# A change to a kernel

A Trainium2 kernel in raw Bass. Each change is traced through the code before it is run; then its result is given, and at the end why.

## The inputs

From the reference program:

~~~python
D_MODEL = 1024
BATCH = 1
SEQ = 256
DEPTH = 2
HEAD_DIM = 64
Q_BLOCK = 128
ROPE_THETA = 10000.0
NORM_EPS = 1e-6
A_HEADS = 8
A_KV_HEADS = 2
IDX_HEADS = 4
IDX_DIM = 64
DSA_TOPK = 256
B_HEADS = 8
B_KV_HEADS = 2
SWA_WINDOW = 128
C_HEADS = 8
C_KV_HEADS = 2
CMP_STRIDE = 16
CMP_LEN = 2 * CMP_STRIDE
CMP_HIDDEN = 128
SLC_BLOCK = 64
SLC_TOPN = 16
NSA_WINDOW = 512
D_HEADS = 8
Q_LORA = 256
KV_LORA = 128
NOPE_DIM = 64
ROPE_DIM = 32
V_DIM = 64
N_EVEN = (DEPTH + 1) // 2
N_ODD = DEPTH // 2
AB_SPLITS = (A_HEADS * HEAD_DIM, A_KV_HEADS * HEAD_DIM, A_KV_HEADS * HEAD_DIM, IDX_HEADS * IDX_DIM, IDX_DIM, IDX_HEADS, A_HEADS * HEAD_DIM, B_HEADS * HEAD_DIM, B_KV_HEADS * HEAD_DIM, B_KV_HEADS * HEAD_DIM, B_HEADS * HEAD_DIM)
AB_COLS = sum(AB_SPLITS)
AB_WIDTH = (A_HEADS + B_HEADS) * HEAD_DIM
CD_SPLITS = (C_HEADS * HEAD_DIM,) + (C_KV_HEADS * HEAD_DIM,) * 6 + (C_HEADS * 3, C_HEADS * HEAD_DIM, Q_LORA, KV_LORA, ROPE_DIM, D_HEADS * V_DIM)
DEPTH_2 = 1
N_MOD = 6
def setup_inputs(seed=0):
    out = dict(first_inputs(seed))
    for name, value in second_inputs(seed + 1).items():
        if name != "x":
            out[name + "_2"] = value
    return out
def setup_inputs(seed=0):
    import zlib
    import numpy as np
    out = dict(_drawn_inputs(seed))
    spreads = {}
    factors = {'a_qk_norm': 8.0,
     'a_kidx_norm': 3.982,
     'b_qk_norm': 8.0,
     'b_sinks': 64.0,
     'cd_norm': 4.69,
     'c_q_norm': 8.0,
     'c_k_norm': 8.0,
     'c_cmp_pe': 4.367,
     'd_q_lat_norm': 8.0,
     'd_kv_lat_norm': 7.853,
     'd_nope_norm': 8.0,
     'd_rope_norm': 8.0,
     'norm1_g_2': 40.739,
     'lambda_q1_2': 8.0,
     'lambda_k1_2': 8.0,
     'lambda_q2_2': 3.318,
     'lambda_k2_2': 8.0,
     'subln_g_2': 200.0,
     'pool_scale_2': 4.389,
     'norm2_g_2': 24.718,
     'b_router_group_2': 44.443,
     'b_router_expert_2': 48.363,
     'final_g_2': 25.505}
    for name, (base, spread) in spreads.items():
        noise = np.random.default_rng([zlib.crc32(name.encode()), seed]).standard_normal(out[name].shape)
        drawn = base * np.exp(spread * noise) if base else spread * noise
        out[name] = jnp.asarray(drawn.astype(out[name].dtype))
    for name, factor in factors.items():
        out[name] = (out[name] * factor).astype(out[name].dtype)
    return out
~~~

## The kernel

This version passes the check below. Parts that the changes do not touch are left out, as marked.

~~~python
import math
from contextlib import ExitStack
import numpy as np
import concourse.bass as bass
from concourse import mybir
P = 128
D = 1024
SEQ = 256
NT = SEQ // P
KD = D // P
HD = 64
NEG = -1.0e30
# ... lines 13 to 23 left out
AB_ORDER = [*((f"qa{h}", 64 * h, 64) for h in PAIRS), *((f"qb{h}", 1604 + 64 * h, 64) for h in PAIRS),
# ... lines 25 to 27 left out
CD_ORDER = [*((f"qc{h}", 64 * h, 64) for h in PAIRS), ("ks", 768, 128), ("kw", 1024, 128), ("kr", 2200, 32),
# ... lines 29 to 38 left out
AB, AB_N = columns(AB_ORDER)
CD, CD_N = columns(CD_ORDER)
CONST_SIZES = [("ident", P), ("cos64", NT * 64), ("sin64", NT * 64), ("cos32", NT * 32), ("sin32", NT * 32),
               ("ccos", 64), ("csin", 64), ("cosE", NT * 16), ("sinE", NT * 16), ("causal", P), ("band", P),
               ("cmpmask", NT * 16), ("rank", 8), ("fold", 64), ("before", P), ("iota", CAP)]
SMALL_SIZES = [("ab_col", KD), ("cd_col", KD), ("qlat_col", 2), ("kvlat_col", 1), ("gain_ab", 5 * 64),
# ... lines 45 to 53 left out
CO, CO_N = offsets(CONST_SIZES)
SM, SM_N = offsets(SMALL_SIZES)
# ... lines 56 to 60 left out
U0 = [0, 8, 16, 20, 24]
def build(nc, x, ab_w, ab_out_w, cd_w, cmp_w1, cmp_w2, uq_w, ukv_w, cd_out_w, ada_w, ada_b, in_w, pool_mt, pool_w,
          router_w, out_w, norm_rows, gate_w, up_w, down_w, consts, smalls, out):
    F32, BF16, U8 = mybir.dt.float32, mybir.dt.bfloat16, mybir.dt.uint8
    ALU, ACT, AX = mybir.AluOpType, mybir.ActivationFunctionType, mybir.AxisListType
    ctx = ExitStack()
    with ctx:
# ... lines 68 to 84 left out
        def upto(name, n):
            return sem(name), before_stage.get(name, 0) + n
        def sem(name):
            name = stage_of.get(name, name)
            if name not in made:
                made[name] = ctx.enter_context(nc.semaphore("s_" + name))
            return made[name]
        ring = [sb(f"ring{i}", [P, SLOT]) for i in range(SLOTS)]
        X = sb("X", [P, NT, D])
        hT = sb("hT", [P, KD, SEQ])
        Y = sb("Y", [P, NT, AB_N])
        MOD = sb("MOD", [P, 6, D])
        QT = sb("QT", [P, 16, SEQ])
        PB = sb("PB", [P, 2, 1024])
        PTB = sb("PTB", [P, 2, 2, 512])
        C = sb("C", [P, CO_N])
        SMB = sb("SMB", [P, SM_N])
# ... lines 102 to 105 left out
        st = sb("st", [P, 64])
        st2 = sb("st2", [P, 64])
        rs = sb("rs", [P, 64])
# ... lines 109 to 127 left out
        bank = [ctx.enter_context(nc.psum_tensor(f"bank{i}", [P, 512], F32)) for i in range(8)]
# ... lines 129 to 132 left out
        def const(name, rows=P):
            a, n = CO[name]
            return C[0:rows, a:a + n]
        def small(name, rows=P):
            a, n = SM[name]
            return SMB[0:rows, a:a + n]
        ident = const("ident")
        scrA = PB[:, :, :].rearrange("p a n -> p (a n)")
        scrB = PTB[:, :, :, :].rearrange("p a b n -> p (a b n)")
        Dq = hT[:, :, :].rearrange("p k n -> p (k n)")[:, 0:1536].rearrange("p (t n) -> p t n", t=NT)
# ... lines 143 to 146 left out
        hid, sig = [QT[:, 4 * i:4 * i + 4, :] for i in range(2)]
        ada_p = QT[:, 13:15, :]
# ... lines 149 to 154 stand in the diff
        HG = qt_flat[:, 1536:1792]
        SEL = part(1792, 256, NT)
        SW = part(2048, 256, NT)
        SWT = part(2304, 256, NT)
        YE = qt_flat[:, 2560:3584]
        ones = qt_flat[:, 3584:3712]
# ... lines 161 to 163 left out
        def add_cols(tag, w, total, k=KD):
            for c in range(-(-total // 512)):
                n = min(512, total - 512 * c)
                chunks.append((f"{tag}{c}", [(0, k * n, k, rows(w, k)[:, :, 512 * c:512 * c + n])],
                               (f"{tag}_mm", 2 * c + 2)))
        def add_ada(lo, hi):
            for c in range(lo, hi):
                chunks.append((f"ada{c}", [(0, SLOT, KD, rows(ada_w, KD)[:, :, 512 * c:512 * c + 512])],
                               ("ada_mm", c + 1)))
        add_cols("abin", ab_w, AB_N)
# ... lines 174 to 198 left out
        Dsq = weights("scratch")[:, 0:2560].rearrange("p (t n) -> p t n", t=NT)
        Drope = [weights("scratch")[:, 2560 + 256 * i:2816 + 256 * i] for i in range(2)]
        def arrived(eng, name):
            i = index[name]
# ... lines 203 to 208 stand in the diff
            if isinstance(e, int) and e == 2 and j == 0:
                halves = [PB[:, :, :].rearrange("p a n -> p (a n)"), PTB[:, :, :, :].rearrange("p a b n -> p (a b n)")]
# ... lines 211 to 213 left out
            n = SLOT // (KD if j < 2 else FC)
# ... lines 215 to 224 left out
        def score_of(u, h):
            kind, g, t = ALL_UNITS[u]
            K = SEQ if (t or kind == "E") else P
            b = 2 * (u % 2)
            if K == P:
                return bank[b][:, h * P:(h + 1) * P]
# ... lines 231 to 242 stand in the diff
                for off, n, k, src in parts:
                    dst = ring[i % SLOTS][:, off:off + n].rearrange("p (k n) -> p k n", k=k)
                    sp.dma_start(dst, src).then_inc(sem(f"slot{i % SLOTS}"), 16)
                if name == "abin5":
                    sp.dma_start(mod_flat[:, 0:3584], ada_b[:, 0:3584]).then_inc(sem("ld_b"), 16)
                    sp.dma_start(RW[:, :, :], router_w.rearrange("(p k) n -> p k n", k=KD)).then_inc(sem("ld_r"), 16)
                if name == "win3":
                    sp.wait_ge(*upto("pv", U0[3]))
                    sp.dma_start(mod_flat[:, 3584:6144], ada_b[:, 3584:6144]).then_inc(sem("ld_b"), 16)
            srcs = [lambda e: gate_w[bass.ds(e, 1), :, :].rearrange("e (p k) f -> p (e k) f", k=KD),
                    lambda e: up_w[bass.ds(e, 1), :, :].rearrange("e (p k) f -> p (e k) f", k=KD),
                    lambda e: down_w[bass.ds(e, 1), :, :].rearrange("e (p c) n -> p (e c) n", c=FC)]
            def load_expert(j, e):
                k = KD if j % 3 < 2 else FC
                sp.dma_start(ring[eslot(j)][:, :].rearrange("p (k n) -> p k n", k=k), srcs[j % 3](e))\
                  .then_inc(sem(f"slot{eslot(j)}"), 16)
            for j in range(6):
                if j == 4:
                    sp.wait_ge(*upto("pT", U0[4]))
                    sp.wait_ge(*upto("pv", U0[4]))
# ... lines 263 to 267 left out
                sp.wait_ge(*upto(s, n))
                load_expert(j, j // 3)
            sp.wait_ge(*upto("moe_xn", NT))
            sp.dma_start(mod_flat[:, D:5 * D].rearrange("p (k n) -> p k n", k=KD), srcs[1](2)).then_inc(sem("ahead1"), 16)
# ... lines 272 to 288 left out
            def gathered_free(j, e):
                sp.wait_ge(*upto(("g_gate", "g_gu", "g_down")[j % 3], e + 1))
            def dense_free(j, e):
                if j % 3 < 2:
                    sp.wait_ge(*upto("gu_mm", e * FC + FC))
                else:
                    sp.wait_ge(*upto("down_mm", e + 1))
            sp.wait_ge(*upto("flag", 1))
            crowded = sp.value_load(crowd[0:1, 0:1], min_val=0, max_val=1)
            with sp.If(crowded == 0):
                load_pairs(gathered_free)
            with sp.Else():
                load_pairs(dense_free)
            for t in range(NT):
# ... lines 303 to 309 stand in the diff
        ROOT = {r[0]: i + 1 for i, r in enumerate(ROOTS)}
        @block.gpsimd
        def _(pool):
            pool.memset(mhalf[:, :], -0.5).then_inc(sem("half"), 1)
            pool.wait_ge(*upto("half", 1))
            for n, (name, a, k) in enumerate(ROOTS):
                r = N_CMP if name == "kc" else P
                pool.wait_ge(*upto("ms", n + 1))
                pool.tensor_tensor(rs[0:r, a:a + k], st2[0:r, a:a + k], mhalf[0:r, a:a + k], ALU.pow)\
                    .then_inc(sem("root"), 1)
        @block.scalar
        def _(act):
            def sumsq(src, dst, name, scratch):
                act.activation(scratch, src, ACT.Square, accum_out=dst).then_inc(sem(name), 1)
            def turned_rows(tag, t, col=None):
                act.wait_ge(*upto(tag + "_T", 2 * t + 1))
                ts = slice(t * P, (t + 1) * P)
                if col is None:
                    act.activation(hT[:, 0:4, ts], bank[4 + 2 * t][:, :].rearrange("p (k n) -> p k n", k=4), ACT.Copy)\
                       .then_inc(sem(tag + "_Ta"), 1)
                    return
                a = SM[col][0]
                for k in range(4):
                    ins = act.activation(hT[:, k, ts], bank[4 + 2 * t][:, k * P:(k + 1) * P], ACT.Copy,
                                         scale=SMB[:, a + k:a + k + 1])
                ins.then_inc(sem(tag + "_Ta"), 1)
            def evac_cols(tag, total, own=None):
                for c in range(-(-total // 512)):
                    n = min(512, total - 512 * c)
                    act.wait_ge(*upto(tag + "_mm", 2 * c + 1))
                    act.activation(Y[:, 0, 512 * c:512 * c + n], bank[(2 * c) % 4][:, 0:n], ACT.Copy)\
                       .then_inc(sem(tag + "_Pa"), 1)
                    if own is not None and c >= own:
                        act.wait_ge(*upto(tag + "_Pv", c))
                        act.wait_ge(*upto(tag + "_mm", 2 * c + 2))
                        act.activation(Y[:, 1, 512 * c:512 * c + n], bank[(2 * c + 1) % 4][:, 0:n], ACT.Copy)\
                           .then_inc(sem(tag + "_Pv"), 1)
                    yield c
# ... lines 348 to 350 left out
            def exp_unit(u):
                kind, g, t = ALL_UNITS[u]
                K = SEQ if (t or kind == "E") else P
# ... lines 354 to 363 left out
            def evac_PT(u):
                if ALL_UNITS[u][2] == 0 and ALL_UNITS[u][0] != "E":
# ... lines 366 to 370 left out
            def attention(part, ada=lambda u: (), after=lambda u: None):
                lo, hi = U0[part], U0[part + 1]
# ... lines 373 to 380 left out
                        exp_unit(u + 2)
                    after(u)
# ... lines 383 to 399 stand in the diff
                act.activation(z, z, ACT.Silu).then_inc(sem("ab_z"), 1)
            for j in range(0, 7, 2):
                act.wait_ge(*upto("abq_T", j + 1))
# ... lines 403 to 408 stand in the diff
            for t in range(NT):
                act.wait_ge(*upto("about_x", 3 + t))
# ... lines 411 to 422 stand in the diff
                act.activation(z, z, ACT.Silu).then_inc(sem("cd_z"), 1)
# ... lines 424 to 439 left out
            act.activation(kcv[0:N_CMP, 2, :], kcv[0:N_CMP, 0, :], ACT.Square).then_inc(sem("kc_sq"), 1)
# ... lines 441 to 459 left out
            for t in range(NT):
                act.activation(Dsq[:, t, 0:768], Dq[:, t, :], ACT.Square).then_inc(sem("d_sq"), 1)
# ... lines 462 to 484 left out
            def heads_squared(t):
                act.wait_ge(*upto("post", U0[3] + 2 * t + 2))
# ... lines 487 to 501 left out
            def silu_gates(e, first=False):
                for c in range(FC):
# ... lines 504 to 506 left out
                    act.activation(sig[:, c, :], bank[c][:, 0:SEQ], ACT.Silu).then_inc(sem("hid_e"), 1)
# ... lines 508 to 552 left out
        def _(v):
            count = {}
            def go(ins, name):
                ins.then_inc(sem(name), 1)
                count[name] = count.get(name, 0) + 1
            def link(ins, name="dve"):
                go(ins, name)
                v.wait_ge(*upto(name, count[name]))
            roots = [0]
            def means(k, scale, rws=P, a=0):
                go(v.tensor_scalar(st2[0:rws, a:a + k], st[0:rws, a:a + k], scale, EPS, ALU.mult, ALU.add), "ms")
            def rooted():
                roots[0] += 1
                v.wait_ge(*upto("root", roots[0]))
            def root(k, scale, rws=P):
                means(k, scale, rws)
                rooted()
            def turned_rows(tag, t, col=None):
                v.wait_ge(*upto(tag + "_T", 2 * t + 2))
                dst = hT[:, 4:8, t * P:(t + 1) * P]
                src = bank[5 + 2 * t][:, :].rearrange("p (k n) -> p k n", k=4)
                if col is None:
                    go(v.tensor_copy(dst, src), tag + "_Tv")
# ... lines 576 to 583 stand in the diff
            def scale_x(name, t, rows_=None):
                v.wait_ge(*upto(name + "_ss", t + 1))
                means(1, 1.0 / D, a=t)
                rooted()
                if rows_ is None:
                    go(v.tensor_scalar(Y[:, t, 0:D], X[:, t, :], rs[:, t:t + 1], None, ALU.mult), name + "_xn")
                else:
                    link(v.scalar_tensor_tensor(out=Y[:, t, 0:D], in0=X[:, t, :], scalar=rs[:, t:t + 1],
                                                in1=MOD[:, rows_[0], :], op0=ALU.mult, op1=ALU.mult))
                    go(v.tensor_tensor(Y[:, t, 0:D], Y[:, t, 0:D], MOD[:, rows_[1], :], ALU.add), name + "_xn")
            def add_x(tag, j, gate=None):
# ... lines 595 to 597 left out
                src = bank[j % 4][:, :]
                if gate is not None:
                    link(v.tensor_tensor(tmp[:, :], src, MOD[:, gate, cols], ALU.mult))
                    src = tmp[:, :]
                link(v.tensor_tensor(X[:, t, cols], X[:, t, cols], src, ALU.add), tag + "_x")
# ... lines 603 to 610 left out
            def heads(ap, n, d=HD):
                return ap.rearrange("p (h d) -> p h d", h=n)
            def bc_heads(ap, n, d=HD, rws=P):
                return ap.unsqueeze(1).to_broadcast([rws, n, d])
            def bc_dim(ap, n, d=HD, rws=P):
                return ap.unsqueeze(2).to_broadcast([rws, n, d])
# ... lines 617 to 628 left out
            def gain_heads(z, name, runs):
                at = 0
                for i, n in enumerate(runs):
                    part, g = heads(z[:, 64 * at:64 * (at + n)], n), small(name)[:, 64 * i:64 * i + 64]
# ... lines 633 to 635 left out
            def max_unit(u):
                kind, g, t = ALL_UNITS[u]
                K = SEQ if (t or kind == "E") else P
# ... lines 639 to 661 left out
            def post(u):
# ... lines 663 to 680 left out
                    link(v.tensor_tensor(Y[:, t, 256 * g:256 * g + 256], tmp[:, 0:256], tmp[:, 256:512], ALU.add), "post")
# ... lines 682 to 688 left out
                        link(v.tensor_tensor(z, z, dst, ALU.mult), "post")
                    else:
                        link(v.tensor_tensor(dst, dst, tmp[:, 0:256], ALU.add), "post")
# ... lines 692 to 694 left out
                    link(v.tensor_tensor(z, z, tmp[:, 0:256], ALU.mult), "post")
# ... lines 696 to 719 left out
            def latent_sums(t):
                v.wait_ge(*upto("d_sq", 2 * t + 2))
                sq = Dsq[:, t, 0:768].rearrange("p (h d) -> p h d", h=8)
# ... lines 723 to 733 left out
            def latent_rope(t):
                q3, k3 = heads(Dq[:, t, :], 8), heads(Dk[:, t, :], 8)
                go(v.tensor_tensor(q3, q3, bc_heads(small("gain_dq"), 8, 96), ALU.mult), "dve")
                go(v.tensor_copy(k3[:, :, 64:96], bc_heads(Y[:, t, CD["kr"]:CD["kr"] + 32], 8, 32)), "dve")
                link(v.tensor_tensor(k3[:, :, 0:64], k3[:, :, 0:64], bc_heads(small("gain_dk"), 8), ALU.mult))
                rope(q3[:, :, 64:96], 8, tab("cos32", t, 32), tab("sin32", t, 32), 32,
                     heads(Drope[0], 8), heads(Drope[1], 8), "d_scr")
            def latents_during(u):
                n = u - U0[1]
                if n < 6:
                    (latent_sums, latent_norm, latent_rope)[n % 3](n // 3)
            def heads_normed(t):
                v.wait_ge(*upto("esub_sq", t + 1))
                o = slice(4 * t, 4 * t + 4)
                link(v.tensor_reduce(st[:, o], heads(Y[:, t, 2048:2560], 4, 128), AX.X, ALU.add))
                means(4, 1.0 / 128, a=4 * t)
                rooted()
                link(v.tensor_scalar(rs[:, o], rs[:, o], 1.0 - LAMBDA_INIT, None, ALU.mult))
                z = heads(Y[:, t, 0:512], 4, 128)
                link(v.tensor_tensor(z, z, bc_dim(rs[:, o], 4, 128), ALU.mult))
                link(v.tensor_tensor(z, z, bc_heads(small("subln"), 4, 128), ALU.mult), "esub")
            def last_during(u):
                ada_rows(u)
                if u == U0[3] + 3:
# ... lines 758 to 766 stand in the diff
            go(v.tensor_copy(bandb[:, :], const("band")), "masks")
# ... lines 768 to 784 stand in the diff
                                 Y[:, t, AB["ki"]:AB["ki"] + 64].unsqueeze(1).to_broadcast([P, 2, 64])), "ki2")
            for j in range(1, 7, 2):
                v.wait_ge(*upto("abq_T", j + 1))
                go(v.tensor_copy(QT[:, 2 * j:2 * j + 2, :], bank[4 + j % 4][:, :]), "abq_Tv")
            v.wait_ge(*upto("ab_z", NT))
# ... lines 790 to 812 stand in the diff
                    if u % 2:
                        K = P * (t + 1)
                        link(v.tensor_scalar(work, work, -2.0e38, NEG, ALU.is_gt, ALU.mult))
                        link(v.tensor_tensor(work[:, K - P:K], work[:, K - P:K], const("causal"), ALU.add))
                        link(v.tensor_copy(dmask[:, t, 0:K], work), "dmask")
                ada_rows(u)
            attention(0, topk_during)
# ... lines 820 to 851 stand in the diff
                    go(v.tensor_copy(QT[:, 2 * j:2 * j + 2, :], bank[4 + j % 4][:, :]), "cdq_Tv")
                else:
                    a = SM["qlat_col"][0]
                    for k in range(2):
                        go(v.tensor_scalar(QT[:, 10 + k, :], bank[5][:, 256 * k:256 * k + 256], SMB[:, a + k:a + k + 1],
# ... lines 857 to 859 left out
            link(v.tensor_scalar(QT[:, 8, :], QT[:, 8, :], SMB[:, a:a + 1], None, ALU.mult), "kvlat")
            pe = small("pe")
            cin = QT[:, 6:8, :].rearrange("p g (n l) -> p g n l", l=16)
            cmp_x = [scrB[:, 1024 * half:1024 * half + 512].rearrange("p (g n l) -> p g n l", g=2, l=16)
                     for half in range(2)]
            go(v.memset(cmp_x[1][:, :, 15, :], 0.0), "cmp_in")
            for half in range(2):
                for g in range(2):
                    n = 16 - half
                    go(v.tensor_tensor(cmp_x[half][:, g, 0:n, :], cin[:, g, half:16, :],
                                       pe[:, 16 * half:16 * half + 16].unsqueeze(1).to_broadcast([P, n, 16]), ALU.add),
# ... lines 871 to 900 left out
            for t in range(NT):
                v.wait_ge(*upto("c_score", t + 1))
                pc = scrA[:, 128 * t:128 * t + 128].rearrange("p (h n) -> p h n", h=8)
                for g in range(2):
                    src = bank[2 * t + g][:, 0:64].rearrange("p (h n) -> p h n", h=4)
# ... lines 906 to 918 left out
                link(v.tensor_tensor(heads(Y[:, t, 0:512], 8), heads(bank[6][:, :], 8), bc_dim(st[:, 16:24], 8), ALU.mult), "c_done")
# ... lines 920 to 924 left out
            for t in range(NT):
                turned_rows("cdm", t)
            a = SM["lambdas"][0]
            for i in range(2):
                link(v.tensor_tensor_reduce(tmp[:, 0:64], SMB[:, a + 128 * i:a + 128 * i + 64],
                                            SMB[:, a + 128 * i + 64:a + 128 * i + 128], 1.0, 0.0, ALU.mult, ALU.add,
# ... lines 931 to 933 left out
            link(v.tensor_scalar(lam[:, 5:6], lam[:, 4:5], LAMBDA_INIT, -1.0, ALU.add, ALU.mult))
            arrived(v, "rows")
            link(v.scalar_tensor_tensor(out=MOD[:, 1, :], in0=MOD[:, 1, :], scalar=1.0, in1=weights("rows")[:, 0:D],
# ... lines 937 to 948 stand in the diff
            for g in range(4):
                v.wait_ge(*upto("pool_d", g + 1))
                go(v.tensor_copy(QT[:, 8 + g, :], bank[g][:, 0:SEQ]), "pool_dv")
            for t in range(NT):
                v.wait_ge(*upto("pool_y", t + 1))
                go(v.tensor_tensor(Y[:, t, 512:1024], bank[6 + t][:, :], small("pool_scale"), ALU.mult), "pool_yv")
            attention(3, last_during)
            heads_normed(1)
            for t in range(NT):
                turned_rows("em", t)
            add_and_norm("wout", "moe", "mx", gate=2, rows_=(4, 3))
            rank = const("rank")
            go(v.memset(ones, 1.0), "ones")
            go(v.memset(zerob[:, :], 0.0), "ones")
            def each(ap, n):
                return ap.unsqueeze(2).to_broadcast([P, NT, n])
            def first_best(vals, n, hot, sc):
                link(v.tensor_reduce(st[:, 0:2], vals, AX.X, ALU.max))
# ... lines 967 to 1006 left out
            def add_experts(t):
                v.wait_ge(*upto("gated", 2 * t + 2))
                v.tensor_tensor(X[:, t, :], X[:, t, :], yacc[t], ALU.add).then_inc(sem("res"), 1)
            def dense_experts():
# ... lines 1011 to 1013 left out
                with v.Fori(0, NE) as e:
                    for c in range(FC):
                        v.wait_ge(*upto("hid_e", e * FC + (c + 1)))
                        v.tensor_tensor(hid[:, c, :], sig[:, c, :], bank[c][:, SEQ:2 * SEQ], ALU.mult).then_inc(sem("hid"), 1)
                    v.wait_ge(*upto("down_mm", e + 1))
                    for j in range(4):
                        t, c = j // 2, j % 2
                        a = yacc[t][:, 512 * c:512 * c + 512]
                        v.scalar_tensor_tensor(out=a, in0=bank[4 + j][:, :], scalar=WT[:, t, bass.ds(e, 1)], in1=a,
                                               op0=ALU.mult, op1=ALU.add).then_inc(sem("acc"), 1)
# ... lines 1024 to 1097 left out
            for t in range(NT):
                v.wait_ge(*upto("fin_ss", t + 1))
                means(1, 1.0 / D, a=t)
                rooted()
                go(v.scalar_tensor_tensor(out=X[:, t, :], in0=X[:, t, :], scalar=rs[:, t:t + 1], in1=MOD[:, 0, :],
# ... lines 1103 to 1110 stand in the diff
                    for src in pieces:
                        n = 1
                        for s in src.shape[1:]:
                            n *= s
                        ins = pe.transpose(bank[4 + j % 4][0:n, at:at + P], src, ident)
                        at += P
                    ins.then_inc(sem(tag + "_T"), 1)
            def turn_rows(tag, base, t):
                for half in range(2):
                    for k in range(4):
                        a = base + 4 * half + k
                        ins = pe.transpose(bank[4 + 2 * t + half][:, k * P:(k + 1) * P], Y[:, t, a:base + D:KD], ident)
# ... lines 1123 to 1125 left out
            def project(tag, total, rows_ready):
                for c in range(-(-total // 512)):
                    n = min(512, total - 512 * c)
                    if c > 0:
                        arrived(pe, f"{tag}{c}")
                    w = weights(f"{tag}{c}")[:, 0:KD * n].rearrange("p (k n) -> p k n", k=KD)
                    for t in range(NT):
                        j = 2 * c + t
                        if c == 0:
                            rows_ready(t)
                            arrived(pe, f"{tag}{c}")
                        if j >= 4:
                            pe.wait_ge(*upto(tag + ("_Pv" if t else "_Pa"), c - 1))
                        for k in range(KD):
                            ins = pe.matmul(bank[j % 4][:, 0:n], hT[:, k, t * P:(t + 1) * P], w[:, k, :],
                                            start=(k == 0), stop=(k == KD - 1))
                        ins.then_inc(sem(tag + "_mm"), 1)
            def normed_rows(name, tag):
                def ready(t):
                    pe.wait_ge(*upto(name + "_xn", t + 1))
                    turn_rows(tag, 0, t)
                return ready
            def score_unit(u):
                kind, g, t = ALL_UNITS[u]
                K = SEQ if (t or kind == "E") else P
                if u >= 2:
                    pe.wait_ge(*upto("exp", 4 * (u - 1)))
# ... lines 1153 to 1159 stand in the diff
                        lhs, rhs = QT[rows_, q + h, t * P:(t + 1) * P], QT[rows_, k, 0:K]
                    elif kind in "SW":
                        lhs, rhs = QT[rows_, h, t * P:(t + 1) * P], QT[rows_, 4 if kind == "S" else 5, 0:K]
                    elif kind == "D":
                        lhs, rhs = QT[0:96, 4 * g + h, t * P:(t + 1) * P], QT[0:96, 8 + 4 * g + h, 0:K]
                    else:
                        r = slice(64 * (h // 2), 64 * (h // 2) + 64)
                        lhs, rhs = QT[r, 2 * g + h % 2, t * P:(t + 1) * P], QT[r, 4 + 2 * g + h % 2, 0:K]
                    ins = pe.matmul(dst, lhs, rhs, start=True, stop=(kind == "E"))
                    if kind == "A":
                        ins = pe.matmul(dst, identb[:, :], dmask[:, t, 0:K], start=False, stop=True)
                    elif kind != "E":
                        if kind == "B" and t == 1:
                            pe.matmul(dst[:, 0:P], identb[:, :], bandb[:, :], start=False, stop=False)
                        ins = pe.matmul(dst[:, K - P:K], identb[:, :], causb[:, :], start=False, stop=True)
# ... lines 1175 to 1188 left out
            def finish_unit(u, hi, ada_chunks):
                kind, g, t = ALL_UNITS[u]
                nb = 2 if (t or kind == "E") else 1
                K = nb * P
# ... lines 1193 to 1196 left out
                for kb in range(nb):
                    for h in range(4):
                        ins = pe.transpose(bank[4 + kb][:, h * P:(h + 1) * P],
                                           PB[:, u % 2, h * K + kb * P:h * K + kb * P + P], ident)
# ... lines 1201 to 1206 stand in the diff
                if nb == 2:
                    pt_a[0] += 1
                    pe.wait_ge(*upto("ptA", pt_a[0]))
                if u > 0:
                    pe.wait_ge(*upto("post", u))
                dv = 128 if kind == "E" else 64
# ... lines 1213 to 1217 left out
            def attention(part, ada_chunks=lambda u: ()):
                lo, hi = U0[part], U0[part + 1]
# ... lines 1220 to 1223 left out
            def ada(c):
# ... lines 1225 to 1227 left out
                w = weights(f"ada{c}")[:, :].rearrange("p (k n) -> p k n", k=KD)
                for k in (0, 2, 4, 6, 1, 3, 5, 7):
                    r = 32 * (k // 2)
                    ins = pe.matmul(bank[7][r:r + 32, :], silu_c[:, k, :], w[:, k, :], start=(k % 2 == 0), stop=(k % 2 == 1))
                ins.then_inc(sem("ada_mm"), 1)
# ... lines 1233 to 1240 stand in the diff
            def pair(y0, j):
                return tr(y0 + P * j)
            pe.wait_ge(*upto("ki2", NT))
            kinds = [pair(AB["qa0"], j) for j in range(4)] + [pair(AB["qb0"], j) for j in range(4)] + \
                [tr(AB["ka"]), tr(AB["kb"]), tr(AB["qi"]), tr(AB["qi"] + 128), [tmp[:, P * t:P * t + P] for t in range(NT)]]
            transposes("abq", [sum(kinds[2 * i:2 * i + 2], []) for i in range(7)])
            pe.wait_ge(*upto("abq_Ta", 4))
            pe.wait_ge(*upto("abq_Tv", 3))
            pe.wait_ge(*upto("masks", 3))
            pe.wait_ge(*upto("abin_Pa", 6))
# ... lines 1251 to 1262 stand in the diff
                if t == 1:
                    pe.wait_ge(*upto("ada_v", 7))
                pe.wait_ge(*upto("post", 6 + 2 * t))
                turn_rows("abm", AB["za"], t)
            project("about", D, first_outputs)
            project("cdin", CD_N, normed_rows("cd", "cdx"))
            pe.wait_ge(*upto("cd_scr", 2))
            cq = CD["cq"]
            kinds = [pair(CD["qc0"], j) for j in range(4)] + [tr(CD["ks"]), tr(CD["kw"]), tr(CD["kc0"]), tr(CD["kc1"])]
            transposes("cdq", [sum(kinds[2 * i:2 * i + 2], []) for i in range(4)] + [tr(CD["ckv"])] +
                       [[Y[:, t, cq + k:cq + 256:2] for k in range(2) for t in range(NT)]])
# ... lines 1274 to 1279 left out
            cin = [scrB[:, 1024 * half:1024 * half + 512].rearrange("p (n l) -> p n l", l=16) for half in range(2)]
# ... lines 1281 to 1327 left out
            for t in range(NT):
# ... lines 1329 to 1331 left out
                for half in range(2):
                    for h in range(4):
                        a = P * t + 64 * half + 16 * h
                        ins = pe.transpose(bank[4 + half][0:N_CMP, h * P:(h + 1) * P], scrA[:, a:a + N_CMP], ident)
# ... lines 1336 to 1339 left out
                for h in range(8):
                    ins = pe.matmul(bank[6][:, 64 * h:64 * h + 64], scrB[0:N_CMP, P * h:P * h + P],
                                    kcv[0:N_CMP, 1, 64 * (h // 4):64 * (h // 4) + 64], start=True, stop=True)
# ... lines 1343 to 1352 stand in the diff
            def second_outputs(t):
                pe.wait_ge(*upto("post", U0[2] + 2 * t + 2))
                turn_rows("cdm", CD["zc"], t)
            project("cdout", D, second_outputs)
            project("win", 2048, normed_rows("e1", "e1x"))
            pe.wait_ge(*upto("e_rope", NT))
            kinds = [tr(128 * j) for j in range(8)]
            transposes("eq", [kinds[2 * i] + kinds[2 * i + 1] for i in range(4)])
            arrived(pe, "pool")
            pool_c = weights("pool")
            pmt = pool_c[:, 0:2048].rearrange("p (a n) -> p a n", a=8)
            for g in range(4):
                for jt in range(NT):
                    ins = pe.matmul(bank[g][:, 0:SEQ], Y[:, jt, 1536 + 128 * g:1664 + 128 * g], pmt[:, 4 * jt + g, :],
# ... lines 1367 to 1371 left out
            for t in range(NT):
                for g in range(4):
# ... lines 1374 to 1380 stand in the diff
                    pe.wait_ge(*upto("ada_v", 12))
                pe.wait_ge(*upto("esub", t + 1))
                turn_rows("em", 0, t)
            project("wout", D, third_outputs)
            rows_ready = normed_rows("moe", "mx")
            for t in range(NT):
                rows_ready(t)
                pe.wait_ge(*upto("ld_r", 16))
                for k in range(KD):
                    ins = pe.matmul(bank[t][:, 0:36], hT[:, k, t * P:(t + 1) * P], RW[:, k, :],
                                    start=(k == 0), stop=(k == KD - 1))
# ... lines 1392 to 1417 left out
            before = const("before")
            pe.matmul(bank[2][:, 0:NE], before, MK[:, 0, :], start=True, stop=True).then_inc(sem("place"), 1)
# ... lines 1420 to 1564 left out
def kernel(**inputs):
# ... lines 1566 to 1572 left out
    ab, b, c = a["a_qk_norm"][0], a["b_qk_norm"][0], a["c_k_norm"][0]
# ... lines 1574 to 1586 left out
    consts, pool_mt = shape_constants()
# ... lines 1588 to 1608 left out
~~~

## The check

Each version is built for the chip and then run in the instruction-level simulator with its race detector on. The run must end, and the outputs must be finite and agree with the reference within bounds. A version can fail by a data race, a semaphore race, a deadlock, NaN or inf, wrong values, a read of memory that it has not written, or a refusal by the build. The simulator fills memory that was never written with NaN and refuses most reads of bytes that still belong to an earlier tile. The race detector takes semaphore waits and drains, with what follows from them, as order. Queue order serves between TensorE's matmuls and transposes, except in the row-tile case below; on another engine it does not order a compute instruction's write after an earlier compute instruction's read, whatever the distance. It also counts as data races, when nothing orders them, two engines on one PSUM bank and 32-partition quadrant, reads included; two matmuls from different row tiles of one tiling mode into one bank and quadrant; and two Pool instructions in which different Q7 cores both read or both write the same 16 partitions, the cores being counted from each operand's start partition. A wait on an engine's compute instruction covers its earlier compute instructions. Most reads of SBUF or PSUM bytes last written under another tensor's name are refused, padding included.

## Change 1, to the kernel above

~~~diff
--- before.py
+++ after.py
@@ -149,6 +149,7 @@
         qt_flat = QT[:, :, :].rearrange("p a n -> p (a n)")
         def part(a, n, k=1):
             return qt_flat[:, a:a + n].rearrange("p (k n) -> p k n", k=k)
+        scratch = [(scrA, scrB), (qt_flat[:, 0:2048], qt_flat[:, 2048:4096])]
         XG = part(0, 1024, KD)
         SIG = qt_flat[:, 1024:1280]
         HID = qt_flat[:, 1280:1536]
@@ -203,6 +204,13 @@
             eng.wait_ge(*upto(f"slot{i % SLOTS}", level[i]))
         def eslot(j):
             return (E0 + j) % SLOTS
+        hT_flat = hT[:, :, :].rearrange("p k n -> p (k n)")
+        def index_psum(t, odd):
+            return bank[2 * t + odd][:, :].rearrange("p (h k) -> p h k", h=2)[:, :, 0:P * (t + 1)]
+        def index_relu(t, odd):
+            K = P * (t + 1)
+            a = 512 + 512 * t + 2 * K * odd
+            return hT_flat[:, a:a + 2 * K].rearrange("p (h k) -> p h k", h=2)
         def ada_during(u):
             return [u] if u < 7 else {U0[3]: [7], U0[3] + 1: [8, 9], U0[3] + 2: [10, 11]}.get(u, [])
         def expert_weight(e, s, j):
@@ -231,12 +239,16 @@
             return bank[b + h // 2][:, (h % 2) * SEQ:(h % 2 + 1) * SEQ]
         @block.sync
         def _(sp):
-            for t in range(NT):
+            def load_x(t):
                 sp.dma_start(X[:, t, :], x[t * P:(t + 1) * P, :]).then_inc(sem(f"ld_x{t}"), 16)
+            load_x(0)
+            sp.dma_start(C[:, 0:P], consts[:, 0:P]).then_inc(sem("ld_id"), 16)
+            sp.dma_start(SMB[:, 0:KD], smalls[:, 0:KD]).then_inc(sem("ld_col"), 16)
+            load_x(1)
             for i, (name, parts, _) in enumerate(chunks):
                 if name == "abin1":
-                    sp.dma_start(C[:, :], consts).then_inc(sem("ld_c"), 16)
-                    sp.dma_start(SMB[:, :], smalls).then_inc(sem("ld_s"), 16)
+                    sp.dma_start(C[:, P:CO_N], consts[:, P:CO_N]).then_inc(sem("ld_c"), 16)
+                    sp.dma_start(SMB[:, KD:SM_N], smalls[:, KD:SM_N]).then_inc(sem("ld_s"), 16)
                 if i >= SLOTS:
                     s, n = chunks[i - SLOTS][2]
                     sp.wait_ge(*upto(s, n))
@@ -303,7 +315,7 @@
                 sp.wait_ge(*upto("out", t + 1))
                 sp.dma_start(out[t * P:(t + 1) * P, :], X[:, t, :]).then_inc(sem("st"), 16)
             sp.wait_ge(*upto("st", 16 * NT))
-        ROOTS = [("ab0", 0, 1), ("ab1", 1, 1), ("abh0", 0, 21), ("abh1", 0, 21), ("cd0", 0, 1), ("cd1", 1, 1), ("cdh0", 0, 15), ("cdh1", 0, 15),
+        ROOTS = [("ab0", 0, 1), ("ab1", 1, 1), ("abh0", 0, 21), ("abh1", 21, 21), ("cd0", 0, 1), ("cd1", 1, 1), ("cdh0", 0, 15), ("cdh1", 15, 15),
                  ("kc", 0, 2), ("dh0", 0, 24), ("dh1", 0, 24), ("e10", 0, 1), ("e11", 1, 1),
                  ("esub0", 0, 4), ("esub1", 4, 4), ("moe0", 0, 1), ("moe1", 1, 1),
                  ("fin0", 0, 1), ("fin1", 1, 1)]
@@ -383,17 +395,16 @@
             for t in range(NT):
                 act.wait_ge(*upto(f"ld_x{t}", 16))
                 squares_of_x("ab", t)
+            act.wait_ge(*upto("ld_col", 16))
+            for t in range(NT):
+                turned_rows("abx", t, "ab_col")
             act.wait_ge(*upto("ld_s", 16))
-            for t in range(NT):
-                turned_rows("abx", t, "ab_col")
             act.activation(cs[:, 1, :], small("c_col"), ACT.Silu).then_inc(sem("c_e"), 1)
             for c in evac_cols("abin", AB_N, 4):
-                if c in (2, 4):
-                    t = c // 4
-                    if t == 1:
-                        act.wait_ge(*upto("ab_scr", 1))
-                    act.wait_ge(*upto("abin_Pa" if t == 0 else "abin_Pv", 3))
-                    act.activation(scrA[:, 0:1344], Y[:, t, 0:1344], ACT.Square).then_inc(sem("ab_sq"), 1)
+                if c == 2:
+                    for t in range(NT):
+                        act.wait_ge(*upto("abin_Pa" if t == 0 else "abin_Pv", 3))
+                        act.activation(scratch[t][0][:, 0:1344], Y[:, t, 0:1344], ACT.Square).then_inc(sem("ab_sq"), 1)
             for t in range(NT):
                 act.wait_ge(*upto("abin_Pa" if t == 0 else "abin_Pv", 6))
                 z = Y[:, t, AB["za"]:AB["za"] + 1024]
@@ -403,6 +414,10 @@
                 n = 2 if j < 6 else 1
                 act.activation(QT[:, 2 * j:2 * j + n, :], bank[4 + j % 4][:, 0:256 * n], ACT.Copy)\
                    .then_inc(sem("abq_Ta"), 1)
+            for t in range(NT):
+                act.wait_ge(*upto("idx", t + 1))
+                for odd in range(2):
+                    act.activation(index_relu(t, odd), index_psum(t, odd), ACT.Relu).then_inc(sem("idx_r"), 1)
             attention(0, ada_during)
             for t in range(NT):
                 turned_rows("abm", t)
@@ -411,12 +426,10 @@
                 squares_of_x("cd", t)
                 turned_rows("cdx", t, "cd_col")
             for c in evac_cols("cdin", CD_N, 3):
-                if c in (2, 4):
-                    t = c // 4
-                    if t == 1:
-                        act.wait_ge(*upto("cd_scr", 1))
-                    act.wait_ge(*upto("cdin_Pa" if t == 0 else "cdin_Pv", 3))
-                    act.activation(scrA[:, 0:1184], Y[:, t, 0:1184], ACT.Square).then_inc(sem("cd_sq"), 1)
+                if c == 2:
+                    for t in range(NT):
+                        act.wait_ge(*upto("cdin_Pa" if t == 0 else "cdin_Pv", 3))
+                        act.activation(scratch[t][0][:, 0:1184], Y[:, t, 0:1184], ACT.Square).then_inc(sem("cd_sq"), 1)
             for t in range(NT):
                 act.wait_ge(*upto("cdin_Pa" if t == 0 else "cdin_Pv", 6))
                 z = Y[:, t, CD["zc"]:CD["zc"] + 1024]
@@ -576,8 +589,8 @@
                 else:
                     a = SM[col][0]
                     go(v.tensor_tensor(dst, src, bc_dim(SMB[:, a + 4:a + 8], 4, P), ALU.mult), tag + "_Tv")
-            def evac_cols(tag, total, own=None):
-                for c in range(-(-total // 512) if own is None else own):
+            def evac_cols(tag, total, cs_):
+                for c in cs_:
                     n = min(512, total - 512 * c)
                     v.wait_ge(*upto(tag + "_mm", 2 * c + 2))
                     go(v.tensor_copy(Y[:, 1, 512 * c:512 * c + n], bank[(2 * c + 1) % 4][:, 0:n]), tag + "_Pv")
@@ -758,9 +771,11 @@
                     heads_normed(0)
             for t in range(NT):
                 scale_x("ab", t)
+            v.wait_ge(*upto("ld_col", 16))
+            for t in range(NT):
+                turned_rows("abx", t, "ab_col")
             v.wait_ge(*upto("ld_s", 16))
-            for t in range(NT):
-                turned_rows("abx", t, "ab_col")
+            v.wait_ge(*upto("ld_id", 16))
             v.wait_ge(*upto("ld_c", 16))
             go(v.tensor_copy(identb[:, :], ident), "masks")
             go(v.tensor_copy(causb[:, :], const("causal")), "masks")
@@ -768,17 +783,21 @@
             v.wait_ge(*upto("c_e", 1))
             go(v.tensor_copy(silu_c[:, :, :], cs[:, 1, :].unsqueeze(2).to_broadcast([P, KD, 32])), "silu_c")
             go(v.memset(share[:, :], 1 / 32), "silu_c")
-            evac_cols("abin", AB_N, 4)
+            evac_cols("abin", AB_N, range(3))
             for t in range(NT):
                 v.wait_ge(*upto("ab_sq", t + 1))
+                link(v.tensor_reduce(st[:, 21 * t:21 * t + 21], heads(scratch[t][0][:, 0:1344], 21), AX.X, ALU.add))
+                means(21, 1.0 / HD, a=21 * t)
+            for t in range(NT):
+                rooted()
                 v.wait_ge(*upto("abin_Pa" if t == 0 else "abin_Pv", 4))
-                link(v.tensor_reduce(st[:, 0:21], heads(scrA[:, 0:1344], 21), AX.X, ALU.add))
-                root(21, 1.0 / HD)
                 z = heads(Y[:, t, 0:1344], 21)
-                link(v.tensor_tensor(z, z, bc_dim(rs[:, 0:21], 21), ALU.mult))
+                link(v.tensor_tensor(z, z, bc_dim(rs[:, 21 * t:21 * t + 21], 21), ALU.mult))
                 gain_heads(Y[:, t, 0:1344], "gain_ab", (8, 8, 2, 2, 1))
                 rope(heads(Y[:, t, 0:1600], 25), 25, tab("cos64", t, 64), tab("sin64", t, 64), 64,
-                     heads(scrA[:, 0:1600], 25), heads(scrB[:, 0:1600], 25), "ab_scr")
+                     *(heads(a[:, 0:1600], 25) for a in scratch[t]), "ab_scr")
+                if t == 0:
+                    evac_cols("abin", AB_N, (3,))
             v.wait_ge(*upto("ab_scr", 2))
             for t in range(NT):
                 go(v.tensor_copy(tmp[:, P * t:P * t + P].rearrange("p (a d) -> p a d", a=2),
@@ -790,23 +809,24 @@
             def index_scores(t):
                 return hT[:, t, 0:P * (t + 1)]
             for t in range(NT):
-                K = P * (t + 1)
                 wi = Y[:, t, AB["wi"]:AB["wi"] + 4]
                 link(v.tensor_scalar(wi, wi, (64 * 4) ** -0.5, None, ALU.mult))
-                work, part = index_scores(t), hT[:, 2, 0:K]
-                v.wait_ge(*upto("idx", t + 1))
+            def index_sum(t):
+                K, wi, work = P * (t + 1), Y[:, t, AB["wi"]:AB["wi"] + 4], index_scores(t)
+                v.wait_ge(*upto("idx_r", 2 * t + 2))
                 for h in range(4):
-                    src = bank[2 * t + h % 2][:, (h // 2) * SEQ:(h // 2) * SEQ + K]
+                    src = index_relu(t, h % 2)[:, h // 2, :]
                     if h == 0:
-                        link(v.tensor_scalar(work, src, 0.0, wi[:, 0:1], ALU.max, ALU.mult))
+                        link(v.tensor_scalar(work, src, wi[:, 0:1], None, ALU.mult))
                     else:
-                        link(v.tensor_scalar(part, src, 0.0, wi[:, h:h + 1], ALU.max, ALU.mult))
-                        link(v.tensor_tensor(work, work, part, ALU.add))
-                link(v.tensor_tensor(work[:, K - P:K], work[:, K - P:K], const("causal"), ALU.add), "idx_v")
+                        link(v.scalar_tensor_tensor(out=work, in0=src, scalar=wi[:, h:h + 1], in1=work, op0=ALU.mult, op1=ALU.add))
+                link(v.tensor_tensor(work[:, K - P:K], work[:, K - P:K], const("causal"), ALU.add))
             def topk_during(u):
                 if u < 4:
                     t = u // 2
                     work = index_scores(t)
+                    if u % 2 == 0:
+                        index_sum(t)
                     for r in range(TOPK_ROUNDS // 2):
                         link(v.max(top8[:, :], work))
                         link(v.match_replace(work, top8[:, :], work, REMOVED))
@@ -820,32 +840,35 @@
             for t in range(NT):
                 turned_rows("abm", t)
             add_and_norm("about", "cd", "cdx", col="cd_col")
-            evac_cols("cdin", CD_N, 3)
+            evac_cols("cdin", CD_N, range(3))
             for t in range(NT):
                 v.wait_ge(*upto("cd_sq", t + 1))
-                v.wait_ge(*upto("cdin_Pa" if t == 0 else "cdin_Pv", 3))
-                go(v.tensor_reduce(st[:, 0:12], heads(scrA[:, 0:768], 12), AX.X, ALU.add), "dve")
-                go(v.tensor_reduce(st[:, 12:13], scrA[:, 768:800], AX.X, ALU.add), "dve")
-                go(v.tensor_reduce(st[:, 13:14], scrA[:, 800:1056], AX.X, ALU.add), "dve")
-                link(v.tensor_reduce(st[:, 14:15], scrA[:, 1056:1184], AX.X, ALU.add))
-                link(v.tensor_scalar(st[:, 12:13], st[:, 12:13], 64 / 32, None, ALU.mult))
-                link(v.tensor_scalar(st[:, 13:14], st[:, 13:14], 64 / 256, None, ALU.mult))
-                link(v.tensor_scalar(st[:, 14:15], st[:, 14:15], 64 / 128, None, ALU.mult))
-                root(15, 1.0 / HD)
+                sq, s0 = scratch[t][0], st[:, 15 * t:15 * t + 15]
+                go(v.tensor_reduce(s0[:, 0:12], heads(sq[:, 0:768], 12), AX.X, ALU.add), "dve")
+                go(v.tensor_reduce(s0[:, 12:13], sq[:, 768:800], AX.X, ALU.add), "dve")
+                go(v.tensor_reduce(s0[:, 13:14], sq[:, 800:1056], AX.X, ALU.add), "dve")
+                link(v.tensor_reduce(s0[:, 14:15], sq[:, 1056:1184], AX.X, ALU.add))
+                link(v.tensor_scalar(s0[:, 12:13], s0[:, 12:13], 64 / 32, None, ALU.mult))
+                link(v.tensor_scalar(s0[:, 13:14], s0[:, 13:14], 64 / 256, None, ALU.mult))
+                link(v.tensor_scalar(s0[:, 14:15], s0[:, 14:15], 64 / 128, None, ALU.mult))
+                means(15, 1.0 / HD, a=15 * t)
+            for t in range(NT):
+                rooted()
+                r0 = rs[:, 15 * t:15 * t + 15]
                 z = heads(Y[:, t, 0:768], 12)
-                link(v.tensor_tensor(z, z, bc_dim(rs[:, 0:12], 12), ALU.mult))
+                link(v.tensor_tensor(z, z, bc_dim(r0[:, 0:12], 12), ALU.mult))
                 gain_heads(Y[:, t, 0:768], "gain_cd", (8, 2, 2))
                 kr = Y[:, t, CD["kr"]:CD["kr"] + 32]
-                link(v.scalar_tensor_tensor(out=kr, in0=kr, scalar=rs[:, 12:13], in1=small("gain_kr"),
+                link(v.scalar_tensor_tensor(out=kr, in0=kr, scalar=r0[:, 12:13], in1=small("gain_kr"),
                                             op0=ALU.mult, op1=ALU.mult))
                 cq = Y[:, t, CD["cq"]:CD["cq"] + 256]
-                link(v.tensor_scalar(cq, cq, rs[:, 13:14], None, ALU.mult))
+                link(v.tensor_scalar(cq, cq, r0[:, 13:14], None, ALU.mult))
                 ck = Y[:, t, CD["ckv"]:CD["ckv"] + 128]
-                link(v.tensor_scalar(ck, ck, rs[:, 14:15], None, ALU.mult))
+                link(v.tensor_scalar(ck, ck, r0[:, 14:15], None, ALU.mult))
                 rope(kr.unsqueeze(1), 1, tab("cos32", t, 32), tab("sin32", t, 32), 32,
-                     scrA[:, 0:32].unsqueeze(1), scrB[:, 0:32].unsqueeze(1), None)
+                     *(a[:, 0:32].unsqueeze(1) for a in scratch[t]), None)
                 rope(z, 12, tab("cos64", t, 64), tab("sin64", t, 64), 64,
-                     heads(scrA[:, 0:768], 12), heads(scrB[:, 0:768], 12), "cd_scr")
+                     *(heads(a[:, 0:768], 12) for a in scratch[t]), "cd_scr")
             for j in range(1, 6, 2):
                 v.wait_ge(*upto("cdq_T", j + 1))
                 if j < 5:
@@ -937,12 +960,13 @@
                                         op0=ALU.add, op1=ALU.mult), "G_rows")
             add_and_norm("cdout", "e1", "e1x", rows_=(1, 0))
             link(v.tensor_copy(MOD[:, 0, :], weights("rows")[:, D:2 * D]), "final_row")
-            evac_cols("win", 2048)
-            for t in range(NT):
-                v.wait_ge(*upto("win_Pa" if t == 0 else "win_Pv", 4))
+            evac_cols("win", 2048, range(2))
+            for t in range(NT):
+                v.wait_ge(*upto("win_Pa" if t == 0 else "win_Pv", 2))
                 rope(heads(Y[:, t, 0:1024], 16)[:, :, 0:16], 16, tab("cosE", t, 16), tab("sinE", t, 16), 16,
                      heads(scrA[:, 0:256], 16), heads(scrB[:, 0:256], 16), "e_rope")
                 v.wait_ge(*upto("e_rope", t + 1))
+            evac_cols("win", 2048, (2, 3))
             for j in range(1, 4, 2):
                 v.wait_ge(*upto("eq_T", j + 1))
                 go(v.tensor_copy(QT[:, 2 * j:2 * j + 2, :], bank[4 + j % 4][:, :]), "eq_Tv")
@@ -1103,8 +1127,9 @@
                                           op0=ALU.mult, op1=ALU.mult), "out")
         @block.tensor
         def _(pe):
-            def transposes(tag, srcs):
+            def transposes(tag, srcs, before=lambda j: None):
                 for j, pieces in enumerate(srcs):
+                    before(j)
                     if j >= 4:
                         pe.wait_ge(*upto(tag + ("_Tv" if j % 2 else "_Ta"), (j - 4) // 2 + 1))
                     at = 0
@@ -1153,7 +1178,7 @@
                 if kind == "A":
                     pe.wait_ge(*upto("dmask", t + 1))
                 rows_ = slice(64 * g, 64 * g + 64)
-                for h in range(4):
+                for h in ((0, 2, 1, 3) if kind == "E" else range(4)):
                     dst = score_of(u, h)
                     if kind in "AB":
                         q, k = (0, 8) if kind == "A" else (4, 9)
@@ -1201,6 +1226,8 @@
                 ins.then_inc(sem("pT"), 1)
                 if u + 2 < hi:
                     score_unit(u + 2)
+                if u == U0[3]:
+                    pe.wait_ge(*upto("pool_yv", 2))
                 for c in ada_chunks:
                     ada(c)
                 pe.wait_ge(*upto("ptV", u + 1))
@@ -1233,8 +1260,9 @@
                 pe.wait_ge(*upto("ada_p", c + 1))
                 pe.matmul(bank[7][:, :], share[:, :], ada_p.rearrange("p a n -> p (a n)"), start=True, stop=True)\
                   .then_inc(sem("ada_s"), 1)
+            pe.wait_ge(*upto("ld_id", 16))
+            project("abin", AB_N, normed_rows("ab", "abx"))
             pe.wait_ge(*upto("ld_c", 16))
-            project("abin", AB_N, normed_rows("ab", "abx"))
             pe.wait_ge(*upto("ab_scr", 2))
             def tr(y0, n=128):
                 return [Y[:, t, y0:y0 + n] for t in range(NT)]
@@ -1251,12 +1279,12 @@
             pe.wait_ge(*upto("abin_Pv", 6))
             for t in range(NT):
                 K = P * (t + 1)
-                for h in (0, 2, 1, 3):
+                for h in range(4):
                     r = slice(64 * (h % 2), 64 * (h % 2) + 64)
                     ins = pe.matmul(bank[2 * t + h % 2][:, (h // 2) * SEQ:(h // 2) * SEQ + K],
                                     QT[r, 10 + h // 2, t * P:(t + 1) * P], QT[r, 12, 0:K], start=True, stop=True)
                 ins.then_inc(sem("idx"), 1)
-            pe.wait_ge(*upto("idx_v", 2))
+            pe.wait_ge(*upto("idx_r", 4))
             pe.wait_ge(*upto("silu_c", 2))
             attention(0, ada_during)
             def first_outputs(t):
@@ -1343,10 +1371,10 @@
                 ins.then_inc(sem("c_pv"), 1)
             pe.wait_ge(*upto("c_done", 2))
             attention(1)
-            pe.wait_ge(*upto("post", U0[2]))
             heads96 = [[src[:, t, 96 * h:96 * h + 96] for t in range(NT)] for src in (Dq, Dk) for h in range(8)]
             pe.wait_ge(*upto("d_scr", 2))
-            transposes("dq", [sum(heads96[2 * i:2 * i + 2], []) for i in range(8)])
+            transposes("dq", [sum(heads96[2 * i:2 * i + 2], []) for i in range(8)],
+                       lambda j: pe.wait_ge(*upto("post", U0[2])) if j == 2 else None)
             pe.wait_ge(*upto("dq_Ta", 4))
             pe.wait_ge(*upto("dq_Tv", 4))
             attention(2)
@@ -1374,7 +1402,6 @@
                     ins = pe.matmul(bank[6 + t][:, 128 * g:128 * g + 128], QT[:, 8 + g, t * P:(t + 1) * P],
                                     pool_c[:, 2048 + 128 * g:2176 + 128 * g], start=True, stop=True)
                 ins.then_inc(sem("pool_y"), 1)
-            pe.wait_ge(*upto("pool_yv", 2))
             attention(3, ada_during)
             def third_outputs(t):
                 if t == 1:
~~~

### Trace

1. Inventory, in the diff's order.
- `scratch`: per-t scratch pairs, t=1 in QT's bytes. `index_psum`, `index_relu`: banks 0-3 and hT.
- Loads: C and SMB split in two, with semaphores `ld_id` and `ld_col`.
- ROOTS: `abh1` at 21, `cdh1` at 15.
- ACT: `ld_col` gate; both squares at c == 2 (abin, cdin); Relu evacuation with `idx_r`.
- DVE: `evac_cols` takes a list; ab and cd sums for both t before the roots; `index_sum` inside `topk_during`, `idx_v` gone; win evacuation split around the E rope.
- PE: `before` hook in `transposes`; E head order; `pool_yv` wait moved; `ld_c` later; index head order; `idx_r` wait; `post` wait for dq moved to j == 2.

2. Split loads. `project("abin", ...)` uses only `ident` from C, `C[:, 0:P]`, behind `ld_id` 16. `ab_col` is SMB 0:8, behind `ld_col` on ACT and DVE. Later users on DVE wait for `ld_id`, `ld_c` and `ld_s`, and PE waits for `ld_c` after the projection. No byte is read ahead of its load.

3. Roots. For ab, st, st2 and rs are used to column 42, for cd to 30; each is `[P, 64]`. The Pool loop also reads `mhalf[0:r, a:a + k]` up to 42, and its allocation is left out. DVE issues ms for t=0 then t=1, then calls `rooted()` twice, which matches ROOTS order. DVE writing st2 21:42 while Pool reads 0:21 touches disjoint columns.

4. Does the abin evacuation deadlock? DVE does c=0,1,2 (Pv 3). ACT at c=2 waits for Pa 3 and Pv 3, and squares both. PE at c=3, t=0 waits for Pa 2, at t=1 for Pv 2, so mm reaches 8. ACT c=3 gives Pa 4, which DVE needs for t=0. DVE ropes, then evacuates c=3 from bank 3, giving Pv 4. ACT c=4 waits for Pv 4, and PE at c=5, t=1 waits for Pv 4. Every wait is fed. For t=1 the rope over 1600 columns needs chunk 3, and DVE waits for Pv 4.

5. Scratch in QT. Squares for t=1 fill 0:1344, the rope uses 0:1600 and 2048:3648. The next QT writes, ACT and DVE `abq` copies, follow `abq_T`, and PE issued those transposes after `ab_scr` 2. For cd the ranges are 0:1184 and 2048:2816; attention 0's PE reads of QT precede the `cdin_mm` that led to Pv 3. `cd_sq` carries the removed Pa 3 wait, since ACT waited for it. The later QT writes follow `cd_scr` 2 through PE.

6. Index scores. Relu destinations: t=0 at 512:768 and 768:1024, t=1 at 1024:1536 and 1536:2048. Sums sit at 0:128 and 256:512, so nothing overlaps. ACT writes after `idx`, which covers PE's abin reads of hT. DVE sums after `idx_r` 2t+2, and PE takes banks 0-3 only after `idx_r` 4. Heads 0,2 use row tile 0 and bank 2t, heads 1,3 row tile 1 and bank 2t+1, so `range(4)` never puts two row tiles in one bank. ACT may read PSUM and write SBUF, so the Relu is legal.

7. E head order (0, 2, 1, 3). Heads 0,1 are rows 0-63 in bank b, heads 2,3 rows 64-127 in bank b+1. Banks stay separate per row tile. Where the score increment sits is left out; the last head is still 3.

8. win split: who orders the pool matmuls after the evacuation? win has four chunks. New DVE order: c=0,1; waits of `win_Pa` 2 or `win_Pv` 2; rope for t=0,1 (`e_rope` 1, 2); then `evac_cols("win", 2048, (2, 3))`. Previously all four evacuations and Pa 4, Pv 4 preceded `e_rope`.
PE: `project("win", ...)` ends with c=3, whose waits are Pa 2 and Pv 2. Then `pe.wait_ge(*upto("e_rope", NT))`. The transposes `eq` have four groups, j=0..3, so `if j >= 4` never waits, and this call has the default `before`. Then `arrived(pe, "pool")`, a DMA slot wait. Then the matmul into `bank[g][:, 0:SEQ]` reading `Y[:, jt, 1536 + 128 * g:...]`. These lines are printed contiguously up to the matmul.
At `e_rope` 2, DVE has done only `win_Pv` 2.

9. Concrete accesses. For g=0, jt=1, PE reads Y[:, 1, 1536:1664], which DVE writes in evacuation c=3 from bank 3, after `e_rope` 2. No semaphore from `win_Pv` 4 reaches PE. For g=1, PE writes bank 1, which DVE's c=2 copy reads (bank (2·2+1)%4 = 1); for g=3, bank 3 likewise. On the ACT side, Y[:, 0, 1536:2048] and banks 0 and 2 come from `win_Pa` 3 and 4, which no DVE wait forwards now. Could the pool chunk's arrival help? Printed chunk release conditions are `_mm` counts, which say PE has finished and nothing of the last two evacuations. Slot arrival therefore does not order them. The Trainium skill's page on PSUM requires two engines on one bank and quadrant to be kept apart by semaphore; here they are not.

10. Does a merged semaphore help? `stage_of` contents are left out. If `e_rope` counted after `win_Pv` on one semaphore, its threshold would include all four, and DVE's own `e_rope` wait before evacuation 2 would never be met. No printed line supports such a merge.

11. Remaining places. `pool_yv` at u == U0[3] stands before `ada` (bank 7) and before the value matmuls; the transposes before it use banks 4 and 5, and pool_y uses 6 and 7. For dq, j=0,1 use banks 4 and 5, whose contents the last unit's `ptV` wait (and `ptA` where waited) had already released; bank 6 at j=2 follows `post`.

12. Weighing. The first fault met is the win split: pool matmuls read the fourth win chunk and overwrite banks 0-3 with only `e_rope` 2 in front, and that no longer implies Pa 4 or Pv 4. The missing order holds on every schedule, so a race detector should report it before any value is compared. Stale Y bytes could also give wrong values, but later. Forecast: a data race between PE and DVE or ACT, in Y or in banks 0-3.

Verdict before the run: it fails with a data race (chance of passing: 5 in 100).

### Result

The version failed with a data race.

~~~text
RaceCondition: Single-core race (core 0)
READ(Y) without proper synchronization with prior op WRITE(Y) which is Activation instruction #196, but this READ is only synchronized with Activation instructions through #194.
Prior Instruction I-689 : ACT Activation wait:S[s_all_mm]>=39 out=[dt.float32@Y_set+1536:[[5768, 128], [1, 512]]] in=[dt.float32@bank2_set:[[512, 128], [1, 512]], 0, 1, 0] func=ActivationFunctionType.Copy  update:S[s_all_Pa]++1
Current Instruction I-3704 :  PE Matmult wait:S[s_slot5]>=112 out=[dt.float32@bank0_set:[[512, 128], [1, 256]]] in=[dt.float32@ring5_set:[[4096, 128], [1, 256]], dt.float32@Y_set+1536:[[5768, 128], [1, 128]]] start_tensor_calc=True stop_tensor_calc=False tile_size=(128, 128) tile_position=(0, 0) 
~~~

## Trying a fix

Steps 8 and 9 found it. I-689 is ACT's fourth win evacuation, bank 2 to `Y_set+1536`; I-3704 is PE's first pool matmul, g=0, jt=0. PE is ordered through Activation #194 only, not #196. The repair must supply `win_Pa` 4, plus `win_Pv` 4 for DVE's half.

~~~diff
--- before.py
+++ after.py
@@ -1387,4 +1387,6 @@
             kinds = [tr(128 * j) for j in range(8)]
             transposes("eq", [kinds[2 * i] + kinds[2 * i + 1] for i in range(4)])
+            pe.wait_ge(*upto("win_Pa", 4))
+            pe.wait_ge(*upto("win_Pv", 4))
             arrived(pe, "pool")
             pool_c = weights("pool")
~~~

The two waits order all four win evacuations of both row halves before the pool matmuls read Y or overwrite banks 0 to 3. The `eq` transposes, on columns 0 to 1023 and banks 4 to 7, stay ahead, so the split survives. No deadlock follows: the evacuations need only `win_mm`, which PE has already issued. The remaining risk is a fault hidden later, chiefly around the moved `pool_yv` wait, where some lines are left out. Chance of passing: 88 in 100.

The patched version passed the check.

The run confirms that no fault is left for the simulator to find on the path that these inputs take; the patched version was not run on a chip. The patch cures the fault. It asks for slightly more order than the first matmul needs: the g=0, jt=0 matmul also waits for `win_Pv` 4, needed from jt=1. "the evacuations need only `win_mm`" is false for DVE's last two: they also stand behind the rope, which waits for `win_Pa` 2.

## Why change 1 failed

The deciding rule, that engines are ordered only through semaphores, is in the Trainium skill's architecture overview. A chip would be exposed too: stale `Y`, and per its PSUM page possibly a `PSUM_COLLISION`.

In the passing kernel, evacuating all chunks and waiting for Pa 4 and Pv 4 before `e_rope` gave the protection.

The trace in hindsight. The forecast was right, and by the real cause; steps 8 and 9 decided it.

Step 10 set aside a merge of `e_rope` with `win_Pv` while `stage_of` was left out. The message shows `s_all_Pa` and `s_all_mm`, so names are shared across stages, yet it confirms that the order was missing. Step 3 left the size of `mhalf` open, and step 7 the place of the score increment. The patched version passed, which settles these for the simulator, along with the closings in steps 4, 5, 6 and 11.

To carry over. When evacuation copies are moved behind a later step whose semaphore another engine waits on, list what that semaphore used to imply, and check that each later read of the copied columns and each reuse of the banks is still ordered after the copies, by a wait of its own or through other waits.
